# A change to a kernel

A Trainium2 kernel in raw Bass. Each change is traced through the code before it is run; then its result is given, and at the end why.

## The inputs

From the reference program:

~~~python
D_MODEL = 1024
BATCH = 1
SEQ = 1024
DEPTH = 1
DEC_BATCH = 1
DEC_SEQ = 32
PAST_LEN = 512
CHUNK = 64
D_PLE = 256
D_MIX = D_MODEL
D_A = D_MIX // 4
H_A = 4
GMLP_CHUNK = 128
D_B = D_MIX // 4
CONV_W = 3
D_C = D_MIX // 2
H_C = 4
DV_C = D_C // H_C
DK_C = DV_C // 2
GATE_RANK = 16
GATE_TAU = 16.0
D_FF = 2816
EPS = 1e-6
SPLIT_SIZES = (D_A, D_A, D_B, D_B, D_B, H_C * DK_C, H_C * DK_C, D_C, D_C, GATE_RANK)
P_TOT = sum(SPLIT_SIZES)
SPLIT_IDX = tuple(int(s) for s in np.cumsum(SPLIT_SIZES)[:-1])
kernel_name = "hybrid_streaming_gmlp_conv_gla_step"
_drawn_inputs = setup_inputs
def setup_inputs(seed: int = 0) -> dict:
    key = jax.random.key(seed)
    ks = jax.random.split(key, 32)
    def nrm(k, shape, scale=1.0):
        return jax.random.normal(k, shape, jnp.float32) * scale
    def gain(k, shape):
        return 1.0 + 0.05 * jax.random.normal(k, shape, jnp.float32)
    return {
        "x_prompt": nrm(ks[0], (BATCH, SEQ, D_MODEL)),
        "x_sample": nrm(ks[1], (DEC_BATCH, DEC_SEQ, D_MODEL)),
        "p_prompt": nrm(ks[2], (DEPTH, BATCH, SEQ, D_PLE)),
        "p_sample": nrm(ks[3], (DEPTH, DEC_BATCH, DEC_SEQ, D_PLE)),
        "state_conv": nrm(ks[4], (DEPTH, DEC_BATCH, CONV_W - 1, D_B)),
        "state_gla": nrm(ks[5], (DEPTH, DEC_BATCH, H_C, DK_C, DV_C), 0.5),
        "norm_ffn1": gain(ks[6], (DEPTH, D_MODEL)),
        "w_ffn1_gate": nrm(ks[7], (DEPTH, D_MODEL, D_FF), D_MODEL ** -0.5),
        "w_ffn1_up": nrm(ks[8], (DEPTH, D_MODEL, D_FF), D_MODEL ** -0.5),
        "w_ffn1_down": nrm(ks[9], (DEPTH, D_FF, D_MODEL), D_FF ** -0.5),
        "norm_mix": gain(ks[10], (DEPTH, D_MODEL)),
        "w_in": nrm(ks[11], (DEPTH, D_MODEL, P_TOT), D_MODEL ** -0.5),
        "w_s": nrm(ks[12], (DEPTH, H_A, GMLP_CHUNK, GMLP_CHUNK), GMLP_CHUNK ** -0.5),
        "b_s": 1.0 + 0.01 * jax.random.normal(ks[13], (DEPTH, H_A, GMLP_CHUNK), jnp.float32),
        "conv_w": nrm(ks[14], (DEPTH, CONV_W, D_B), CONV_W ** -0.5),
        "w_gate2": nrm(ks[15], (DEPTH, GATE_RANK, H_C * DK_C), GATE_RANK ** -0.5),
        "b_gate2": nrm(ks[16], (DEPTH, H_C * DK_C), 0.1),
        "gla_norm": gain(ks[17], (DEPTH, D_C)),
        "w_o": nrm(ks[18], (DEPTH, D_MIX, D_MODEL), D_MIX ** -0.5),
        "norm_ffn2": gain(ks[19], (DEPTH, D_MODEL)),
        "w_ffn2_gate": nrm(ks[20], (DEPTH, D_MODEL, D_FF), D_MODEL ** -0.5),
        "w_ffn2_up": nrm(ks[21], (DEPTH, D_MODEL, D_FF), D_MODEL ** -0.5),
        "w_ffn2_down": nrm(ks[22], (DEPTH, D_FF, D_MODEL), D_FF ** -0.5),
        "norm_ple": gain(ks[23], (DEPTH, D_MODEL)),
        "w_ple_gate": nrm(ks[24], (DEPTH, D_MODEL, D_MODEL), D_MODEL ** -0.5),
        "w_ple_proj": nrm(ks[25], (DEPTH, D_PLE, D_MODEL), D_PLE ** -0.5),
        "final_norm": gain(ks[26], (D_MODEL,)),
    }
def setup_inputs(seed=0):
    import zlib
    import numpy as np
    out = dict(_drawn_inputs(seed))
    spreads = {}
    factors = {'b_s': 8.0, 'gla_norm': 3.966, 'norm_ffn2': 3.879, 'norm_ple': 8.0}
    for name, (base, spread) in spreads.items():
        noise = np.random.default_rng([zlib.crc32(name.encode()), seed]).standard_normal(out[name].shape)
        drawn = base * np.exp(spread * noise) if base else spread * noise
        out[name] = __import__('jax').numpy.asarray(drawn.astype(out[name].dtype))
    for name, factor in factors.items():
        out[name] = (out[name] * factor).astype(out[name].dtype)
    return out
~~~

## The kernel

This version passes the check below. Parts that the changes do not touch are left out, as marked.

~~~python
from contextlib import ExitStack
import concourse.bass as bass
from concourse import mybir
P = 128
F32 = mybir.dt.float32
F32R = mybir.dt.float32r
ALU = mybir.AluOpType
ACT = mybir.ActivationFunctionType
def hybrid_trunk(nc, a, o):
    (y_prompt, y_sample, conv_prompt, gla_prompt, conv_sample, gla_sample, v_sample) = o
    depth, batch, seq, d_ple = a["p_prompt"].shape
    _, dec_batch, dec, d = a["x_sample"].shape[0:1] + a["x_sample"].shape[0:1] + a["x_sample"].shape[1:]
    assert depth == 1 and batch == 1 and dec_batch == 1
    ff = a["w_ffn1_gate"].shape[2]
    T = seq + dec
    KT = d // P
    FT = ff // P
    NB = 3
    TB = T // NB
    assert TB * NB == T and TB <= 512 and FT % 2 == 0
    NTILE = seq // P
    heads, dk, dv = a["state_gla"].shape[2:]
    L = 64
    NPAIR = heads // 2
    d_a = a["w_s"].shape[1] * 64
    rank = a["w_gate2"].shape[1]
# ... lines 27 to 32 left out
    PAIRS = FT // 2
    STEP = 6
    SET_A, SET_B = 0, 1
    uses = [0, 0]
    released = [[], []]
# ... lines 38 to 55 left out
        def down(self, j, pair=PAIRS - 1):
            return j % 2, (self.a, self.b)[j % 2] + STEP * pair + 2 + j // 2
    ffn1 = Ffn()
    g_gl = take(SET_A)
    u_gl = take_unit(g_gl)
    g_va = [take(SET_B), take(SET_A)]
    u_va = [take_unit(g) for g in g_va]
    g_z = [take(SET_B), take(SET_A)]
    g_qkv = [take((SET_B, SET_A)[i % 2]) for i in range(8)]
# ... lines 65 to 67 left out
    g_r = g_big[NTILE:] + [take((SET_B, SET_A)[i % 2]) for i in range(3)]
    u_r = u_big[NTILE:] + [take_unit(g) for g in g_r[1:]]
    g_wo = [take((SET_A, SET_B)[j % 2]) for j in range(KT)]
    u_wo = [take_unit(g) for g in g_wo]
    ffn2 = Ffn()
# ... lines 73 to 78 stand in the diff
    def at_step(value, i, add=STEP):
        return value + add * i
# ... lines 81 to 87 left out
    with ctx:
        base = (nc.sbuf_base + 63) // 64 * 64
        top = [base]
        def at(name, shape, dt=F32, offset=None):
            n = 4
            for s in shape[1:]:
                n *= s
            if offset is None:
                offset = top[0]
                top[0] += (n + 31) // 32 * 32
            return nc.alloc_sbuf_tensor_at(name, shape, dt, offset=offset)
        x = at("x", [P, KT, T])
        late = x
        xh = at("xh", [P, KT, T], F32R)
        xl = at("xl", [P, KT, T], F32R)
        wst = [at(f"wst{b}", [P, KT, P]) for b in range(2)]
        wh = [at(f"wh{b}", [P, KT, P], F32R) for b in range(2)]
        wl = [at(f"wl{b}", [P, KT, P], F32R) for b in range(2)]
        r = at("r", [P, T])
        acc = at("acc", [P, T])
        ident = at("ident", [P, P])
        ones = at("ones", [P, P])
# ... lines 110 to 115 stand in the diff
        hh = at("hh", [P, 2, T], F32R)
        hl = at("hl", [P, 2, T], F32R)
        tg = at("tg", [P, T])
        sg = at("sg", [P, T])
        sr = at("sr", [P, T])
        h32 = at("h32", [P, T])
        sq = at("sq", [P, 2, T])
# ... lines 123 to 129 left out
        xin = at("xin", [P, NTILE, d], offset=ple)
        ffn_end = max(ffn_end, ple + NTILE * d * 4)
        xin_s = tg[:, 0:d]
        diag = sq[:, 0, :]
        top[0] = phase
        mix = at("mix", [P, 12, T])
        K_, KE, V_, VA, Q_ = 0, 2, 4, 8, 10
        st_a = at("st_a", [P, 10, P])
        st_q = at("st_q", [P, heads, P])
# ... lines 139 to 143 left out
        bias = at("bias", [P, NPAIR, P])
# ... lines 145 to 148 left out
        w2 = at("w2", [P, 2 * P])
        ln = at("ln", [P, 16])
        keep_hi = at("keep_hi", [P, P])
# ... lines 152 to 158 stand in the diff
        ZW = T + 4
        zp = flat[:, 0:2 * ZW].rearrange("p (c t) -> p c t", c=2)
# ... lines 161 to 165 left out
        ps = ctx.enter_context(nc.psum_tensor("ps", [P, 8, 512], F32))
        SETS = (0, 3)
        x_dram = nc.dram_tensor("x_spill", [P, KT, T], F32).ap()
        def sem(name):
            return ctx.enter_context(nc.semaphore(name))
        w_landed = [sem(f"w_landed{b}") for b in range(2)]
        w_hi = sem("w_hi")
        w_lo = sem("w_lo")
        full = [sem("full_a"), sem("full_b")]
        free = [sem("free_a"), sem("free_b")]
        up_block = sem("up_block")
# ... lines 177 to 187 stand in the diff
        sq_added = sem("sq_added")
        rs_cols = sem("rs_cols")
# ... lines 190 to 199 left out
        spilled = sem("spilled")
        reloaded = sem("reloaded")
        ws_landed = sem("ws_landed")
        mix_in = sem("mix_in")
# ... lines 204 to 216 left out
        ke_set = sem("ke_set")
        zeroed = sem("zeroed")
        st_a_set = sem("st_a_set")
        st_q_set = sem("st_q_set")
        tile_t = sem("tile_t")
        a_full = sem("a_full")
# ... lines 223 to 226 left out
        a_bounded = sem("a_bounded")
# ... lines 228 to 252 left out
        y_lo = sem("y_lo")
# ... lines 254 to 272 left out
        def banks(s):
            return ps[:, SETS[s]:SETS[s] + NB, 0:TB]
        def over_token_tiles(eng, body):
            body(0, 0)
            body(0, 1)
            with eng.Fori(1, NTILE // 2) as p:
                body(p, 0)
                body(p, 1)
            body(NTILE // 2, 0, dec)
        def y_of(k):
            return mix[:, (VA, VA + 1, Q_, Q_ + 1, V_, V_ + 1, V_ + 2, V_ + 3)[k], :]
# ... lines 284 to 289 stand in the diff
            return t.rearrange("p (b n) -> p b n", b=NB)
        ROWS = [("norm_ffn1", KT), ("norm_mix", KT), ("norm_ffn2", KT), ("norm_ple", KT),
                ("gla_norm", heads), ("conv_w", 6), ("state_conv", 4), ("b_gate2", 2)]
        row_of, n_rows = {}, 0
# ... lines 294 to 298 left out
        def gain(norm, j):
            return cols[:, GAIN[norm] + j:GAIN[norm] + j + 1]
        def late_weights(i):
            return (COL_B + i) if i < 6 else (COL_U + i - 6)
        def wait_used(eng, n, i=0):
# ... lines 304 to 308 left out
        def _(sp):
            def load(n, src, i=0, dst=None):
                b = n % 2
                if not (isinstance(i, int) and n + STEP * i < 2):
                    sp.wait_ge(w_lo, at_step(n - 1, i))
# ... lines 314 to 321 stand in the diff
                for half in range(2):
                    n = f.unit + 4 + half
                    src = wd[0, bass.ds(i * 2 * P, 2 * P), half * 4 * P:(half + 1) * 4 * P]
                    load(n, src.rearrange("(k p) n -> p k n", p=P), i,
# ... lines 326 to 357 stand in the diff
                    for e in range(2):
                        sp.dma_start(s_in[64 * e:64 * e + 64, :, :],
                                     a["state_gla"][0, 0].rearrange("(q e) k v -> e k q v", e=2)[e]
                                     ).then_inc(mix_in, 16)
                    sp.dma_start(ws_in[:], a["w_s"][0].rearrange("h i j -> i h j")).then_inc(ws_landed, 16)
# ... lines 363 to 376 left out
            for j in range(KT):
                load(u_wo[j], column_tile(a["w_o"], slice(j * P, j * P + P)))
# ... lines 379 to 385 stand in the diff
            sp.wait_ge(state_out, 16 * N_STATE_OUT)
            sp.dma_start(pnat[:, 0:NTILE, :], a["p_prompt"][0, 0].rearrange("(t p) c -> p t c", p=P)
                         ).then_inc(p_in, 16)
            sp.dma_start(pnat[0:dec, NTILE, :], a["p_sample"][0, 0]).then_inc(p_in, 16)
            sp.dma_start(wpst[:], a["w_ple_proj"][0].rearrange("(k p) n -> p k n", p=P)).then_inc(p_in, 16)
# ... lines 391 to 398 left out
            for t in range(NTILE + 1):
# ... lines 400 to 402 left out
                else:
                    sp.dma_start(y_sample[0], y_out(t)[P - dec:P]).then_inc(outs[t % 2], 16)
            for b in range(2):
                sp.wait_ge(outs[b], 16 * ((NTILE + 2 - b) // 2))
            sp.wait_ge(state_out, 16 * N_STATE_OUT)
        @block.gpsimd
# ... lines 409 to 417 stand in the diff
                if n_h is not None:
                    pool.wait_ge(h_set, n_h)
                pool.tensor_tensor(sr[:], sg[:], r[:], ALU.mult).then_inc(g_silu_r, 1)
# ... lines 421 to 429 left out
            pool.memset(ones[:], 1.0).then_inc(ones_set, 1)
            pool.memset(eps[:], EPS).then_inc(ones_set, 1)
            pool.memset(ident[:], 0.0).then_inc(ones_set, 1)
            pool.wait_ge(ones_set, 3)
            pool.affine_select(out=ident[:], in_=ident[:], compare_op=ALU.not_equal, fill=1.0, base=0,
# ... lines 435 to 441 stand in the diff
                        ).then_inc(reset_set, 1)
# ... lines 443 to 465 left out
            pool.memset(st_q[:], 0.0).then_inc(zeroed, 1)
            pool.wait_ge(g_cum, 2)
            pool.wait_ge(ke_set, NPAIR)
            pool.wait_ge(free[SET_A], released[SET_A][g_qkv[7][1]])
# ... lines 470 to 480 stand in the diff
                pool.memset(zp[:, c, 0:2], 0.0)
                first = row_of["state_conv"] + c
# ... lines 483 to 513 left out
        def _(act):
            def split_hi(n, i=0, width=P):
                b = n % 2
# ... lines 517 to 535 stand in the diff
                               ).then_inc(r_set, 1)
                act.wait_ge(r_full, 2 * norm + 2)
                act.activation(r[:, seq:T], ps[:, 6, 0:dec], ACT.Copy).then_inc(r_set, 1)
# ... lines 539 to 574 left out
            def p_copies():
                for g in range(NROUND):
                    act.wait_ge(p_full, g + 1)
# ... lines 578 to 591 stand in the diff
                pair(i)
# ... lines 593 to 620 left out
            def mixers(p, e, w=P):
                t = 2 * p + e
                first = isinstance(t, int) and t == 0
                if first:
                    act.wait_ge(zeroed, 3)
                    act.wait_ge(free[SET_B], released[SET_B][g_qkv[0][1]])
                    act.wait_ge(free[SET_A], released[SET_A][g_qkv[1][1]])
                else:
                    act.wait_ge(o_full, t)
                for m in range(2):
                    last = act.activation(st_q[64 * m:64 * m + 64, m:heads:2, 0:w],
                                          mix[64 * m:64 * m + 64, Q_:Q_ + 2, bass.ds(t * P, w)], ACT.Copy)
                last.then_inc(st_q_set, 1)
                n = u_big[0] + 1 + e
                act.wait_ge(w_landed[n % 2], 16 * (n // 2 + 1 + p))
                act.wait_ge(full[SET_A], g_big[0][1] + t)
                act.activation(wh[n % 2][:], wst[n % 2][:], ACT.Copy).then_inc(w_hi, 1)
                act.wait_ge(tile_t, t + 1)
                if not first:
                    act.wait_ge(o_full, t)
                act.activation(v_n[0:w, :], ps[0:w, 3, :], ACT.Copy).then_inc(v_n_set, 1)
                act.wait_ge(ln_mean, t + 1)
                act.activation(ln[0:w, 8:9], ln[0:w, 7:8], ACT.Sqrt, bias=eps[0:w]).then_inc(ln_root, 1)
                act.wait_ge(o_full, t + 1)
                act.activation(mix[:, V_:V_ + heads, bass.ds(t * P, w)],
                               ps[:, 6, :].rearrange("p (h i) -> p h i", h=heads)[:, :, 0:w], ACT.Copy
                               ).then_inc(o_set, 1)
# ... lines 648 to 652 left out
            def o_root(h):
# ... lines 654 to 657 left out
                act.activation(rcol[0:dec, NTILE:NTILE + 1], ps[0:dec, 6, NTILE:NTILE + 1], ACT.Sqrt,
                               bias=eps[0:dec], scale=1.0 / dv).then_inc(orms_set, 1)
            def gate_silu(h):
                s, use = g_r[h]
# ... lines 662 to 668 stand in the diff
                elif k < 4:
# ... lines 670 to 695 left out
            for j in range(KT):
                if j < KT - 1:
                    if j > 0:
# ... lines 699 to 709 stand in the diff
            act.activation(wph[:], wpst[:], ACT.Copy).then_inc(wp_hi, 1)
            with act.Fori(1, PAIRS - 1) as i:
# ... lines 712 to 735 left out
        def _(dve):
# ... lines 737 to 746 stand in the diff
                dve.reciprocal(ricol[:, 0:NTILE], rcol[:, 0:NTILE])
                dve.reciprocal(ricol[0:dec, NTILE:NTILE + 1], rcol[0:dec, NTILE:NTILE + 1]).then_inc(*n_set[0])
# ... lines 749 to 757 left out
            def ffn(f, before, norm):
                def pair(i, first=False, last=False):
# ... lines 760 to 798 left out
                    for j in range(KT):
# ... lines 800 to 806 left out
                        dve.scalar_tensor_tensor(blocks(x[:, j, :]), banks(s), 0.5, blocks(x[:, j, :]),
                                                 ALU.mult, ALU.add).then_inc(free[s], 1)
                        if last and j > 0:
                            x_lo(norm + 1, j - 1)
# ... lines 811 to 833 stand in the diff
                pair(i)
# ... lines 835 to 839 left out
            def keep(use, slot):
                src = result(use)
                dve.tensor_tensor(blocks(mix[:, slot, :]), src, blocks(r[:]), ALU.mult
                                  ).then_inc(free[use[0]], 1)
            split_lo(u_va[0])
            finish_norm(1)
            split_lo(u_va[1])
# ... lines 847 to 853 stand in the diff
            keep(g_va[1], VA + 1)
            split_lo(u_qkv[1])
            dve.wait_ge(ws_full, 1)
            dve.tensor_copy(ws_t[:], ps[:, 6, :].rearrange("p (h i) -> p h i", h=heads)).then_inc(ws_set, 1)
            for c in range(NPAIR):
                s, use = g_z[c]
# ... lines 860 to 901 left out
            def mixers(p, e, w=P):
# ... lines 903 to 957 left out
                if not sample:
                    dve.wait_ge(o_full, t + 1)
                    dve.wait_ge(s1_set, t + 1)
                    for c in range(NPAIR):
                        last = dve.scalar_tensor_tensor(s0[:, c, :], s1[:, c, :],
                                                        decay[:, c, bass.ds(2 * t + 1, 1)],
                                                        ps[:, 7, 2 * P + c * P:3 * P + c * P],
                                                        ALU.mult, ALU.add)
                    last.then_inc(s0_set, 1)
# ... lines 967 to 974 stand in the diff
                src = result(g_r[h])
# ... lines 976 to 1033 left out
                y_part(k)
            dve.wait_ge(reloaded, 16)
# ... lines 1036 to 1047 stand in the diff
            dve.tensor_tensor(wpl[:], wpst[:], wph[:].bitcast(F32), ALU.subtract).then_inc(wp_lo, 1)
            with dve.Fori(1, PAIRS - 1) as i:
# ... lines 1050 to 1082 left out
        def _(pe):
            def mm(out, w_, x_, start, stop, skip=False):
                return pe.matmul(out, w_, x_, start=start, stop=stop)
            def wait_free(s, use, i=0):
                if isinstance(i, int) and i == 0:
                    if use > 0:
                        pe.wait_ge(free[s], released[s][use - 1])
                else:
                    step = RELEASES[s]
                    pe.wait_ge(free[s], at_step(released[s][use - 1 + STEP] - step, i, step))
            def three_passes(out, w_hi_, w_lo_, x_hi_, x_lo_, blks, start, stop):
                for w_, x_ in ((w_hi_, x_hi_), (w_hi_, x_lo_), (w_lo_, x_hi_)):
                    for blk in blks:
                        last = pe.matmul(out(blk), w_, x_[:, blk * TB:blk * TB + TB],
# ... lines 1097 to 1103 stand in the diff
                    return three_passes(lambda blk: ps[:, SETS[s] + blk, 0:TB], wh[b][:, k, :],
                                        wl[b][:, k, :], xh[:, k, :], xl[:, k, :], blks, k == 0, k == KT - 1)
                if by_block is not None:
                    for blk in range(NB):
                        for k in range(KT):
                            last = tile(k, (blk,))
                        last.then_inc(up_block if blk < NB - 1 else full[s], 1)
                    return
                for k in range(KT):
                    if ready is not None:
                        pe.wait_ge(ready[0], ready[1] + k + 1)
# ... lines 1115 to 1120 stand in the diff
                pe.wait_ge(rows_sem, rows_val)
                for t in range(NTILE + 1):
                    w = P if t < NTILE else dec
                    last = pe.matmul(ps[0:w, 6, t:t + 1], column_sums[:, t * P:t * P + w], ones[:, 0:1],
                                     start=True, stop=True)
                last.then_inc(signal, 1)
            def spread(dg, signal):
# ... lines 1128 to 1130 left out
                last.then_inc(signal, 1)
            def spread_sample(dg, signal):
# ... lines 1133 to 1139 stand in the diff
            def norm_spread_sample(norm):
                pe.wait_ge(r_set, 2 * norm + 1)
                spread_sample(diag, r_full)
            def ffn(f, before, norm, last_hooks={}):
                def pair(i, first=False, last=False):
# ... lines 1145 to 1156 stand in the diff
                    pe.wait_ge(h_set, nh + 1)
                    project(n + 3, SET_B, i, by_block=True)
                    for j in range(KT):
# ... lines 1160 to 1167 left out
                        def down(q, blks):
                            m = q * 4 + j % 4
                            return three_passes(lambda blk: ps[:, SETS[s] + blk, 0:TB], wh[b][:, m, :],
                                                wl[b][:, m, :], hh[:, q, :], hl[:, q, :], blks,
                                                q == 0, q == 1)
# ... lines 1173 to 1175 left out
                        if j == 0:
                            for blk in range(NB):
                                pe.wait_ge(h_lo, nh + 2 + blk)
                                last_mm = down(1, (blk,))
                        else:
# ... lines 1181 to 1211 stand in the diff
            pe.wait_ge(r_set, 4)
# ... lines 1213 to 1226 stand in the diff
                wait_free(s, use)
                project(u, s)
            pe.wait_ge(ws_set, 1)
            def mixers(p, e, w=P):
                t = 2 * p + e
# ... lines 1232 to 1257 stand in the diff
                pe.wait_ge(free[SET_A], released[SET_A][g_big[0][1]] - 1 + t)
# ... lines 1259 to 1316 left out
            for done_with_bank in (gm_set, va_n_set, a_bounded):
# ... lines 1318 to 1327 stand in the diff
                else:
# ... lines 1329 to 1338 left out
                pair(i)
# ... lines 1340 to 1346 stand in the diff
                    wait_free(*g_proj[0])
# ... lines 1348 to 1383 left out
    _, batch, dec, _ = inputs["p_sample"].shape
    heads, dk, dv = inputs["state_gla"].shape[2:]
# ... lines 1386 to 1393 left out
~~~

## The check

Each version is built for the chip and then run in the instruction-level simulator with its race detector on. The run must end, and the outputs must be finite and agree with the reference within bounds. A version can fail by a data race, a semaphore race, a deadlock, NaN or inf, wrong values, a read of memory that it has not written, or a refusal by the build. The simulator fills memory that was never written with NaN and refuses most reads of bytes that still belong to an earlier tile.

## Change 1, to the kernel above

~~~diff
--- before.py
+++ after.py
@@ -73,6 +73,10 @@
     g_gate = [take(SET_A) for _ in range(KT)]
     g_proj = [take(SET_B, counted=False) for _ in range(KT)]
     u_ple = [take_unit(g) for g in g_gate]
+    TILE_ENDS = [-(-(b + 1) * TB // P) for b in range(NB)]
+    BY_ACT = [1, 4, 7]
+    def xg_before(norm):
+        return KT * (norm + NB - 1) if norm > 0 else 0
     RELEASES = (STEP, STEP - 2)
     NROUND = 3
     N_STATE_OUT = 9
@@ -110,6 +114,7 @@
         rows = at("rows", [P, P])
         cols = at("cols", [P, 48])
         eps = at("eps", [P, 1])
+        ss = at("ss", [P, 9])
         rcol = at("rcol", [P, 9])
         ricol = at("ricol", [P, 9])
         phase = top[0]
@@ -152,7 +157,7 @@
         keep_lo = at("keep_lo", [P, P])
         top[0] = max(top[0], ffn_end)
         assert top[0] <= nc.sbuf_usable_end, (top[0], nc.sbuf_usable_end)
-        gl = st_a[0:rank].rearrange("p a b -> p (a b)")[:, 0:T]
+        gl = st_a[0:2 * rank].rearrange("p a b -> p (a b)")[:, 0:T]
         ws_in = st_q
         reset = acc
         flat = mix[:].rearrange("p a b -> p (a b)")
@@ -177,11 +182,15 @@
         ones_set = sem("ones_set")
         mask_set = sem("mask_set")
         small_in = sem("small_in")
-        x_in = [sem(f"x_in{i}") for i in range(3)]
+        gain_in = sem("gain_in")
+        x_in = [sem(f"x_in{i}") for i in range(NTILE + 1)]
         rows_t = sem("rows_t")
         cols_set = sem("cols_set")
         xt_full = sem("xt_full")
-        xt_done = sem("xt_done")
+        xt_dve = sem("xt_dve")
+        xt_act = sem("xt_act")
+        x_sq = sem("x_sq")
+        xh_used = sem("xh_used")
         xg_hi = sem("xg_hi")
         xg_lo = sem("xg_lo")
         sq_set = sem("sq_set")
@@ -284,6 +293,17 @@
         g_final = pnat[:].rearrange("p a b -> p (a b)")[:, 0:d]
         def y_out(t):
             return sq[:, t % 2, 0:d]
+        def x_ps(t):
+            b = 3 + 2 * (t % 2)
+            return ps[:, b:b + 2, :].rearrange("p b (j n) -> p (b j) n", n=P)
+        def rows_of(t):
+            return slice(t * P, min(t * P + P, T))
+        def wait_copied(eng, n):
+            by_act = sum(t < n for t in BY_ACT)
+            if n > by_act:
+                eng.wait_ge(xt_dve, n - by_act)
+            if by_act:
+                eng.wait_ge(xt_act, by_act)
         def fin_ps(t):
             return ps[:, 2 * (t % 2):2 * (t % 2) + 2, :]
         def blocks(t):
@@ -314,8 +334,8 @@
                 sp.dma_start(wst[b][:] if dst is None else dst, src).then_inc(w_landed[b], 16)
             def column_tile(w, cs):
                 return w[0, :, cs].rearrange("(k p) n -> p k n", p=P)
-            def load_pair(f, wg, wu, wd, i):
-                for q in range(2):
+            def load_pair(f, wg, wu, wd, i, loaded=0):
+                for q in range(loaded, 2):
                     cs = bass.ds(i * 2 * P + q * P, P)
                     load(f.unit + 2 * q, column_tile(wg, cs), i)
                     load(f.unit + 2 * q + 1, column_tile(wu, cs), i)
@@ -326,32 +346,47 @@
                          wst[n % 2][:].rearrange("p (k q) n -> p k (q n)", k=2))
             ffn_w1 = (a["w_ffn1_gate"], a["w_ffn1_up"], a["w_ffn1_down"])
             ffn_w2 = (a["w_ffn2_gate"], a["w_ffn2_up"], a["w_ffn2_down"])
-            for name, n in ROWS:
+            def load_row(name, n, signal):
                 v = a[name][0] if name != "state_conv" else a[name][0, 0]
                 v = v.rearrange("w (c p) -> (w c) p", p=P) if len(v.shape) == 2 else \
                     v.rearrange("(c p) -> c p", p=P)
-                sp.dma_start(rows[row_of[name]:row_of[name] + n, :], v).then_inc(small_in, 16)
-            xp = a["x_prompt"][0].rearrange("(t p) d -> p t d", p=P)
-            for g in range(2):
-                sp.dma_start(xin[:, 4 * g:4 * g + 4, :], xp[:, 4 * g:4 * g + 4, :]).then_inc(x_in[g], 16)
-            sp.dma_start(xin_s[0:dec, :], a["x_sample"][0]).then_inc(x_in[2], 16)
-            load_pair(ffn1, *ffn_w1, 0)
+                sp.dma_start(rows[row_of[name]:row_of[name] + n, :], v).then_inc(signal, 16)
+            def load_x(t):
+                if t < NTILE:
+                    sp.dma_start(xin[:, t, :], a["x_prompt"][0, t * P:t * P + P, :]).then_inc(x_in[t], 16)
+                else:
+                    sp.dma_start(xin_s[0:dec, :], a["x_sample"][0]).then_inc(x_in[t], 16)
+            load_x(0)
+            load_row(*ROWS[0], gain_in)
+            for t in range(1, TILE_ENDS[0]):
+                load_x(t)
+            load(ffn1.unit, column_tile(ffn_w1[0], slice(0, P)))
+            for t in range(TILE_ENDS[0], TILE_ENDS[1]):
+                load_x(t)
+            for name, n in ROWS[1:]:
+                load_row(name, n, small_in)
+            for t in range(TILE_ENDS[1], NTILE + 1):
+                load_x(t)
+            load(ffn1.unit + 1, column_tile(ffn_w1[1], slice(0, P)))
+            load_pair(ffn1, *ffn_w1, 0, loaded=1)
             with sp.Fori(1, PAIRS) as i:
                 load_pair(ffn1, *ffn_w1, i)
             load(u_gl, column_tile(a["w_in"], slice(COL_GL, COL_GL + rank)),
                  dst=wst[u_gl % 2][:, :, 0:rank])
-            for j in (KT - 2, KT - 1):
-                s, use = ffn1.down(j)
-                sp.wait_ge(free[s], released[s][use])
-            sp.dma_start(x_dram, x[:]).then_inc(spilled, 16)
             tiles = [COL_VA, COL_VA + 1, COL_Q, COL_Q + 1, COL_K, COL_K + 1, COL_V, COL_V + 1,
                      COL_V + 2, COL_V + 3] + [COL_B + i for i in range(6)] + [COL_U, COL_U + 1] + \
                     [COL_R + i for i in range(heads)]
             for i, c in enumerate(tiles):
                 load(u_va[0] + i, column_tile(a["w_in"], slice(c * P, c * P + P)))
                 if i == 0:
-                    sp.wait_ge(rs_cols, 2)
-                    sp.dma_start(w2[0:rank, :], a["w_gate2"][0]).then_inc(mix_in, 16)
+                    for j in range(KT):
+                        s, use = ffn1.down(j)
+                        sp.wait_ge(free[s], released[s][use])
+                        sp.dma_start(x_dram[:, j, :], x[:, j, :]).then_inc(spilled, 16)
+                if i == 1:
+                    sp.wait_ge(rs_cols, 1)
+                    for m in range(2):
+                        sp.dma_start(w2[m * rank:m * rank + rank, :], a["w_gate2"][0]).then_inc(mix_in, 16)
                     for h in range(heads):
                         sp.dma_start(bias[64 * (h % 2):64 * (h % 2) + 64, h // 2, :],
                                      a["b_s"][0, h:h + 1, :].broadcast_to([64, P])).then_inc(mix_in, 16)
@@ -379,7 +414,7 @@
                 if j == 0:
                     sp.wait_ge(ya_set, 2)
                     sp.wait_ge(yb_set, 2)
-                    sp.wait_ge(spilled, 16)
+                    sp.wait_ge(spilled, 16 * KT)
                     sp.dma_start(x[:], x_dram).then_inc(reloaded, 16)
             load_pair(ffn2, *ffn_w2, 0)
             sp.wait_ge(y_lo, KT)
@@ -409,9 +444,9 @@
         def _(pool):
             def add_squares(norm):
                 for j in range(1, KT):
-                    pool.wait_ge(sq_set, KT * norm + j + 1)
+                    pool.wait_ge(sq_set, KT * (norm - 1) + j + 1)
                     if j > 1:
-                        pool.wait_ge(sq_added, (KT - 1) * norm + j - 1)
+                        pool.wait_ge(sq_added, (KT - 1) * (norm - 1) + j - 1)
                     pool.tensor_tensor(acc[:], acc[:], sq[:, j % 2, :], ALU.add).then_inc(sq_added, 1)
             def silu_times_r(n_silu, n_h):
                 pool.wait_ge(g_silu, n_silu)
@@ -435,7 +470,7 @@
                                pattern=[[-1, P]], channel_multiplier=1).then_inc(ones_set, 1)
             ffn_pairs(0)
             add_squares(1)
-            pool.wait_ge(rs_cols, 2)
+            pool.wait_ge(rs_cols, 1)
             pool.memset(reset[:], 1.0).then_inc(reset_set, 1)
             pool.wait_ge(reset_set, 1)
             pool.memset(reset[:].rearrange("p (b n) -> p b n", n=dec)[:, 0:T // dec:L // dec, 0:1], 0.0
@@ -470,11 +505,13 @@
             def mixers(p, e, w=P):
                 t = 2 * p + e
                 tok = bass.ds(t * P, w)
-                first = isinstance(t, int) and t == 0
-                if not first:
+                if not (isinstance(t, int) and t == 1):
                     pool.wait_ge(a_full, t)
                 pool.tensor_copy(st_a[:, :, 0:w], mix[:, 0:10, tok]).then_inc(st_a_set, 1)
-            over_token_tiles(pool, mixers)
+            mixers(0, 1)
+            with pool.Fori(1, NTILE // 2) as p:
+                mixers(p, 0)
+                mixers(p, 1)
             pool.wait_ge(a_full, NTILE + 1)
             pool.wait_ge(free[SET_A], released[SET_A][g_big[NTILE - 1][1]])
             for c in range(2):
@@ -517,19 +554,33 @@
                 act.wait_ge(w_landed[b], 16 * (n // 2 + 1 + STEP // 2 * i))
                 wait_used(act, n, i)
                 act.activation(wh[b][:, :, 0:width], wst[b][:, :, 0:width], ACT.Copy).then_inc(w_hi, 1)
+            def x_square(t):
+                w = P if t < NTILE else dec
+                src = xin[:, t, :] if t < NTILE else xin_s[0:dec, :]
+                act.wait_ge(x_in[t], 16)
+                if t > 0:
+                    act.wait_ge(x_sq, t)
+                act.activation(sg[0:w, 0:d], src, ACT.Square, accum_out=ss[0:w, t:t + 1]).then_inc(x_sq, 1)
             def x_hi(norm, j):
                 act.activation(xh[:, j, :], x[:, j, :], ACT.Copy, scale=gain(norm, j)).then_inc(xg_hi, 1)
             def square(norm, j):
-                if j == 0 and norm > 0:
-                    act.wait_ge(rs_cols, norm)
+                if j == 0 and norm > 1:
+                    act.wait_ge(rs_cols, norm - 1)
                 if j > 2:
-                    act.wait_ge(sq_added, (KT - 1) * norm + j - 2)
+                    act.wait_ge(sq_added, (KT - 1) * (norm - 1) + j - 2)
                 act.activation(acc[:] if j == 0 else sq[:, j % 2, :], x[:, j, :], ACT.Square
                                ).then_inc(sq_set, 1)
             def finish_norm(norm):
-                act.wait_ge(rs_cols, norm + 1)
-                act.activation(rcol[:, 0:NTILE], ps[:, 6, 0:NTILE], ACT.Sqrt, bias=eps[:], scale=1.0 / d)
-                act.activation(rcol[0:dec, NTILE:NTILE + 1], ps[0:dec, 6, NTILE:NTILE + 1], ACT.Sqrt,
+                if norm == 0:
+                    for t in range(TILE_ENDS[1] - 1, NTILE + 1):
+                        x_square(t)
+                    act.wait_ge(x_sq, NTILE + 1)
+                    sums_ = ss
+                else:
+                    act.wait_ge(rs_cols, norm)
+                    sums_ = ps[:, 6, :]
+                act.activation(rcol[:, 0:NTILE], sums_[:, 0:NTILE], ACT.Sqrt, bias=eps[:], scale=1.0 / d)
+                act.activation(rcol[0:dec, NTILE:NTILE + 1], sums_[0:dec, NTILE:NTILE + 1], ACT.Sqrt,
                                bias=eps[0:dec], scale=1.0 / d).then_inc(rms_set, 1)
                 act.wait_ge(r_full, 2 * norm + 1)
                 act.activation(r[:, 0:seq].rearrange("p (b n) -> p b n", b=2), ps[:, 6:8, :], ACT.Copy
@@ -578,14 +629,24 @@
                     w = min(4 * P, T - 4 * P * g)
                     act.activation(p_t[:, :, 4 * P * g:4 * P * g + w], ps[:, 6:8, 0:w], ACT.Copy
                                    ).then_inc(p_copied, 1)
-            act.wait_ge(cols_set, 1)
-            act.wait_ge(xt_done, NTILE + 1)
-            for j in range(KT):
-                x_hi(0, j)
-                if j == 0:
+            copied = squared = 0
+            for blk in range(NB):
+                for t in range(copied, TILE_ENDS[blk]):
+                    if t in BY_ACT:
+                        act.wait_ge(xt_full, t + 1)
+                        act.activation(x[:, :, rows_of(t)], x_ps(t)[:, :, 0:rows_of(t).stop - t * P],
+                                       ACT.Copy).then_inc(xt_act, 1)
+                copied = TILE_ENDS[blk]
+                if blk == 0:
                     split_hi(ffn1.unit)
-            for j in range(KT):
-                square(0, j)
+                    act.wait_ge(cols_set, 1)
+                wait_copied(act, copied)
+                cs = slice(blk * TB, blk * TB + TB)
+                for j in range(KT):
+                    act.activation(xh[:, j, cs], x[:, j, cs], ACT.Copy, scale=gain(0, j)).then_inc(xg_hi, 1)
+                for t in range(squared, TILE_ENDS[blk] - 1 if blk < NB - 1 else squared):
+                    x_square(t)
+                    squared = t + 1
             pair = ffn(ffn1, 0, 0)
             pair(0, first=True)
             with act.Fori(1, PAIRS - 1) as i:
@@ -662,7 +723,9 @@
                 act.wait_ge(free[s], released[s][use])
                 act.activation(r_gate[:], r_gate[:], ACT.Silu).then_inc(r_silu, 1)
             def y_part(k):
-                if k == 0:
+                if k < KT - 1:
+                    act.wait_ge(xh_used, k + 1)
+                else:
                     act.wait_ge(full[g_r[3][0]], g_r[3][1] + 1)
                 if k < 2:
                     act.wait_ge(ya_set, k + 1)
@@ -699,11 +762,13 @@
                         split_hi(u_wo[j + 1])
                 else:
                     split_hi(ffn2.unit)
+                    for k in range(KT - 1):
+                        act.wait_ge(xh_used, KT - 1 + k + 1)
+                        x_hi(2, k)
                 s, use = g_wo[j]
                 act.wait_ge(free[s], released[s][use])
                 square(2, j)
-            for j in range(KT):
-                x_hi(2, j)
+            x_hi(2, KT - 1)
             pair = ffn(ffn2, PAIRS, 2, p_copies)
             pair(0, first=True)
             act.wait_ge(p_in, 48)
@@ -737,10 +802,11 @@
             def split_lo(n, i=0, width=P):
                 b = n % 2
                 dve.wait_ge(w_hi, at_step(n + 1, i))
-                dve.tensor_tensor(wl[b][:, :, 0:width], wst[b][:, :, 0:width],
+                low = wh[b][:, :, rank:2 * rank] if width == rank else wl[b][:]
+                dve.tensor_tensor(low, wst[b][:, :, 0:width],
                                   wh[b][:, :, 0:width].bitcast(F32), ALU.subtract).then_inc(w_lo, 1)
             def x_lo(norm, j):
-                dve.wait_ge(xg_hi, KT * norm + j + 1)
+                dve.wait_ge(xg_hi, xg_before(norm) + j + 1)
                 dve.scalar_tensor_tensor(xl[:, j, :], x[:, j, :], gain(norm, j), xh[:, j, :].bitcast(F32),
                                          ALU.mult, ALU.subtract).then_inc(xg_lo, 1)
             def on_diagonals(dg, n_set):
@@ -811,23 +877,29 @@
                     if last:
                         x_lo(norm + 1, KT - 1)
                 return pair
-            dve.wait_ge(rows_t, 1)
-            dve.tensor_copy(cols[:], ps[:, 7, 0:n_rows]).then_inc(cols_set, 1)
-            for t in range(NTILE + 1):
-                w = P if t < NTILE else dec
-                dve.wait_ge(xt_full, t + 1)
-                dve.tensor_copy(x[:, :, t * P:t * P + w],
-                                ps[:, 2 * (t % 2):2 * (t % 2) + 2, :].rearrange("p b (j n) -> p (b j) n", n=P)
-                                [:, :, 0:w]).then_inc(xt_done, 1)
-            for j in range(KT):
-                x_lo(0, j)
-                if j == 0:
+            copied = 0
+            for blk in range(NB):
+                for t in range(copied, TILE_ENDS[blk]):
+                    if t not in BY_ACT:
+                        dve.wait_ge(xt_full, t + 1)
+                        dve.tensor_copy(x[:, :, rows_of(t)], x_ps(t)[:, :, 0:rows_of(t).stop - t * P]
+                                        ).then_inc(xt_dve, 1)
+                    if t == 0:
+                        dve.wait_ge(rows_t, 1)
+                        dve.tensor_copy(cols[:, 0:KT], ps[:, 7, 0:KT]).then_inc(cols_set, 1)
+                copied = TILE_ENDS[blk]
+                if blk == 0:
                     split_lo(ffn1.unit)
-            for j in range(1, KT):
-                dve.wait_ge(sq_set, j + 1)
-                if j > 1:
-                    dve.wait_ge(sq_added, j - 1)
-                dve.tensor_tensor(acc[:], acc[:], sq[:, j % 2, :], ALU.add).then_inc(sq_added, 1)
+                wait_copied(dve, copied)
+                cs = slice(blk * TB, blk * TB + TB)
+                for j in range(KT):
+                    dve.wait_ge(xg_hi, KT * blk + j + 1)
+                    if blk == 0 and j == 0:
+                        dve.wait_ge(cols_set, 1)
+                    dve.scalar_tensor_tensor(xl[:, j, cs], x[:, j, cs], gain(0, j), xh[:, j, cs].bitcast(F32),
+                                             ALU.mult, ALU.subtract).then_inc(xg_lo, 1)
+            dve.wait_ge(rows_t, 2)
+            dve.tensor_copy(cols[:, KT:n_rows], ps[:, 7, KT:n_rows]).then_inc(cols_set, 1)
             pair = ffn(ffn1, 0, 0)
             pair(0, first=True)
             with dve.Fori(1, PAIRS - 1) as i:
@@ -847,7 +919,7 @@
             dve.wait_ge(r_set, 4)
             s, use = g_gl
             dve.wait_ge(full[s], use + 1)
-            dve.tensor_tensor(blocks(gl), banks(s)[0:rank], blocks(r[0:rank]), ALU.mult
+            dve.tensor_tensor(blocks(gl), banks(s)[0:2 * rank], blocks(r[0:2 * rank]), ALU.mult
                               ).then_inc(free[s], 1)
             split_lo(u_qkv[0])
             keep(g_va[0], VA)
@@ -967,8 +1039,8 @@
                     dve.wait_ge(full[SET_A], g_big[0][1] + 1 + t)
                     dve.tensor_tensor(blocks(late[:, bass.ds(t, 1), :].rearrange("p a n -> p (a n)")),
                                       banks(SET_A), blocks(r[:]), ALU.mult).then_inc(free[SET_A], 1)
-            dve.wait_ge(spilled, 16)
-            dve.wait_ge(mix_in, 16 * 7)
+            dve.wait_ge(spilled, 16 * KT)
+            dve.wait_ge(mix_in, 16 * 8)
             dve.wait_ge(mask_set, 6)
             over_token_tiles(dve, mixers)
             def scale_r(h):
@@ -1036,12 +1108,15 @@
             for j in range(KT):
                 if 0 < j < KT - 1:
                     split_lo(u_wo[j + 1])
+                if j == KT - 1:
+                    split_lo(ffn2.unit)
+                    for k in range(KT - 2):
+                        x_lo(2, k)
                 src = result(g_wo[j])
                 dve.tensor_tensor(blocks(x[:, j, :]), src, blocks(x[:, j, :]), ALU.add
                                   ).then_inc(free[g_wo[j][0]], 1)
-            split_lo(ffn2.unit)
-            for j in range(KT):
-                x_lo(2, j)
+            for k in range(KT - 2, KT):
+                x_lo(2, k)
             pair = ffn(ffn2, PAIRS, 2)
             pair(0, first=True)
             dve.wait_ge(wp_hi, 1)
@@ -1097,7 +1172,7 @@
                                          start=start and w_ is w_hi_ and x_ is x_hi_,
                                          stop=stop and w_ is w_lo_)
                 return last
-            def project(n, s, i=0, ready=None, hooks={}, by_block=None):
+            def project(n, s, i=0, ready=None, hooks={}, by_block=None, tell_used=False):
                 pe.wait_ge(w_lo, at_step(n + 1, i))
                 b = n % 2
                 def tile(k, blks):
@@ -1115,6 +1190,8 @@
                     last = tile(k, range(NB))
                     if k == KT - 1:
                         last.then_inc(full[s], 1)
+                    elif tell_used:
+                        last.then_inc(xh_used, 1)
                     if k in hooks:
                         hooks[k]()
             def sums(column_sums, rows_sem, rows_val, signal):
@@ -1133,7 +1210,7 @@
                 pe.matmul(ps[:, 6, 0:dec], ones[0:dec, :], dg[0:dec, seq:T], start=True, stop=True
                           ).then_inc(signal, 1)
             def norm_sums(norm):
-                sums(acc, sq_added, (KT - 1) * (norm + 1), rs_cols)
+                sums(acc, sq_added, (KT - 1) * norm, rs_cols)
             def norm_spread(norm):
                 pe.wait_ge(diag_set, norm + 1)
                 spread(diag, r_full)
@@ -1145,12 +1222,14 @@
                     k = before + i
                     nh = (1 + NB) * k
                     n = f.unit
-                    wait_free(SET_A, f.a, i)
-                    project(n, SET_A, i, (xg_lo, KT * norm) if first else None,
-                            {3: lambda: norm_sums(norm)} if first else last_hooks if last else {})
+                    if not (first and norm == 0):
+                        wait_free(SET_A, f.a, i)
+                        project(n, SET_A, i, (xg_lo, xg_before(norm)) if first else None,
+                                {6: lambda: norm_sums(norm)} if first else last_hooks if last else {})
                     wait_free(SET_B, f.b, i)
+                    at_k = (6, 7) if norm == 0 else (2, 5)
                     project(n + 1, SET_B, i, None,
-                            {0: lambda: norm_spread(norm), 4: lambda: norm_spread_sample(norm)}
+                            {at_k[0]: lambda: norm_spread(norm), at_k[1]: lambda: norm_spread_sample(norm)}
                             if first else {})
                     wait_free(SET_A, f.a + 1, i)
                     project(n + 2, SET_A, i)
@@ -1181,31 +1260,60 @@
                             last_mm = down(1, range(NB))
                         last_mm.then_inc(full[s], 1)
                 return pair
-            pe.wait_ge(ones_set, 4)
-            pe.wait_ge(small_in, 16 * len(ROWS))
-            pe.transpose(ps[:, 7, 0:n_rows], rows[0:n_rows, :], ident[0:n_rows, 0:n_rows]).then_inc(rows_t, 1)
-            for t in range(NTILE + 1):
-                if t % 4 == 0:
-                    pe.wait_ge(x_in[t // 4], 16)
+            def x_tile(t):
+                pe.wait_ge(x_in[t], 16)
                 if t > 1:
-                    pe.wait_ge(xt_done, t - 1)
+                    wait_copied(pe, t - 1)
                 w = P if t < NTILE else dec
                 src = xin[:, t, :] if t < NTILE else xin_s[0:dec, :]
                 for j in range(KT):
-                    last = pe.transpose(ps[:, 2 * (t % 2) + j // 4, j % 4 * P:j % 4 * P + w],
-                                        src[:, j * P:j * P + P], ident[0:w, 0:w])
+                    last = pe.transpose(x_ps(t)[:, j, 0:w], src[:, j * P:j * P + P], ident[0:w, 0:w])
                 last.then_inc(xt_full, 1)
-            pe.wait_ge(xt_done, NTILE + 1)
+            def rows_as_columns(n):
+                pe.transpose(ps[:, 7, 0:n], rows[0:n, :], ident[0:n, 0:n]).then_inc(rows_t, 1)
+            pe.wait_ge(ones_set, 4)
+            x_tile(0)
+            pe.wait_ge(gain_in, 16)
+            rows_as_columns(KT)
+            for t in range(1, TILE_ENDS[0] + 1):
+                x_tile(t)
+            pe.wait_ge(w_lo, 1)
+            for blk in range(NB):
+                for k in range(KT):
+                    pe.wait_ge(xg_lo, KT * blk + k + 1)
+                    last = three_passes(lambda blk: ps[:, blk, 0:TB], wh[0][:, k, :], wl[0][:, k, :],
+                                        xh[:, k, :], xl[:, k, :], (blk,), k == 0, k == KT - 1)
+                if blk < NB - 1:
+                    for t in range((TILE_ENDS[0] + 1, TILE_ENDS[1])[blk], (TILE_ENDS[1], NTILE + 1)[blk]):
+                        x_tile(t)
+            last.then_inc(full[SET_A], 1)
+            pe.wait_ge(small_in, 16 * (len(ROWS) - 1))
             pe.wait_ge(cols_set, 1)
+            rows_as_columns(n_rows)
+            wait_copied(pe, NTILE + 1)
+            pe.wait_ge(cols_set, 2)
             pair = ffn(ffn1, 0, 0)
             pair(0, first=True)
             with pe.Fori(1, PAIRS - 1) as i:
                 pair(i)
             pair(PAIRS - 1, last=True)
+            def project_rank(n, s):
+                pe.wait_ge(w_lo, n + 1)
+                for k in range(KT):
+                    pe.wait_ge(xg_lo, xg_before(1) + k + 1)
+                    for x_ in (xh, xl):
+                        for blk in range(NB):
+                            last = pe.matmul(ps[0:2 * rank, SETS[s] + blk, 0:TB], wh[n % 2][:, k, 0:2 * rank],
+                                             x_[:, k, blk * TB:blk * TB + TB],
+                                             start=k == 0 and x_ is xh, stop=k == KT - 1 and x_ is xl)
+                    if k == KT - 1:
+                        last.then_inc(full[s], 1)
+                    if k == 6:
+                        norm_sums(1)
             wait_free(*g_gl)
-            project(u_gl, SET_A, 0, (xg_lo, KT), {3: lambda: norm_sums(1)})
+            project_rank(u_gl, SET_A)
             wait_free(*g_va[0])
-            project(u_va[0], SET_B, hooks={0: lambda: norm_spread(1), 4: lambda: norm_spread_sample(1)})
+            project(u_va[0], SET_B, hooks={1: lambda: norm_spread(1), 4: lambda: norm_spread_sample(1)})
             wait_free(*g_va[1])
             project(u_va[1], SET_A)
             pe.wait_ge(ws_masked, 1)
@@ -1213,14 +1321,14 @@
             for h in range(heads):
                 last = pe.transpose(ps[:, 6, h * P:h * P + P], ws_in[:, h, :], ident[:])
             last.then_inc(ws_full, 1)
-            pe.wait_ge(mix_in, 16 * 7)
+            pe.wait_ge(mix_in, 16 * 8)
             s, use = g_gl
             pe.wait_ge(free[s], released[s][use])
             for c in range(NPAIR):
                 s, use = g_z[c]
                 wait_free(s, use)
                 for blk in range(NB):
-                    last = pe.matmul(ps[:, SETS[s] + blk, 0:TB], w2[0:rank, c * P:c * P + P],
+                    last = pe.matmul(ps[:, SETS[s] + blk, 0:TB], w2[0:2 * rank, c * P:c * P + P],
                                      gl[:, blk * TB:blk * TB + TB], start=True, stop=True)
                 last.then_inc(full[s], 1)
             for u, (s, use) in zip(u_qkv, g_qkv):
@@ -1232,26 +1340,38 @@
                 first = isinstance(t, int) and t == 0
                 sample = w < P
                 nblk = 1 if sample else 2
-                pe.wait_ge(st_a_set, t + 1)
+                if first or sample:
+                    stat = mix[:, 0:10, t * P:t * P + w]
+                else:
+                    stat = st_a[:]
+                    pe.wait_ge(st_a_set, t)
+                def attention():
+                    pe.wait_ge(st_q_set, t + 1)
+                    if first:
+                        pe.wait_ge(free[SET_B], released[SET_B][g_qkv[6][1]])
+                        pe.wait_ge(ke_set, NPAIR)
+                    else:
+                        pe.wait_ge(a_bounded, t)
+                    for h in range(heads):
+                        last = pe.matmul(ps[0:w, 5, h * P:h * P + w], stat[:, K_ + h // 2, 0:w],
+                                         st_q[:, h, 0:w], start=True, stop=True)
+                    last.then_inc(a_full, 1)
                 if first:
-                    pe.wait_ge(free[SET_B], released[SET_B][g_qkv[6][1]])
+                    attention()
                 else:
                     pe.wait_ge(gm_set, t)
                     pe.wait_ge(va_n_set, t)
+                for c in range(2):
+                    pe.transpose(ps[0:w, 4, c * P:c * P + P], stat[:, KE + c, :], ident[:])
+                for c in range(2):
+                    pe.transpose(ps[0:w, 4, 2 * P + c * P:3 * P + c * P], stat[:, VA + c, :], ident[:])
                 for h in range(heads):
-                    pe.transpose(ps[:, 3, h * P:h * P + P], st_a[:, V_ + h, :], ident[:])
-                for c in range(2):
-                    pe.transpose(ps[:, 4, c * P:c * P + P], st_a[:, KE + c, :], ident[:])
-                for c in range(2):
-                    last = pe.transpose(ps[:, 4, 2 * P + c * P:3 * P + c * P], st_a[:, VA + c, :], ident[:])
+                    if first and h == heads - 1:
+                        pe.wait_ge(free[SET_A], released[SET_A][g_qkv[7][1]])
+                    last = pe.transpose(ps[0:w, 3, h * P:h * P + P], stat[:, V_ + h, :], ident[:])
                 last.then_inc(tile_t, 1)
-                pe.wait_ge(st_q_set, t + 1)
                 if not first:
-                    pe.wait_ge(a_bounded, t)
-                for h in range(heads):
-                    last = pe.matmul(ps[0:w, 5, h * P:h * P + w], st_a[:, K_ + h // 2, 0:w],
-                                     st_q[:, h, 0:w], start=True, stop=True)
-                last.then_inc(a_full, 1)
+                    attention()
                 n = u_big[0] + e
                 b = n % 2
                 pe.wait_ge(w_lo, n + 1 + 2 * p)
@@ -1318,10 +1438,10 @@
                 pe.wait_ge(done_with_bank, NTILE + 1)
             for h in range(1, heads):
                 wait_free(*g_r[h])
-                project(u_r[h], g_r[h][0], hooks=r_hooks[h - 1])
+                project(u_r[h], g_r[h][0], hooks=r_hooks[h - 1], tell_used=h == heads - 1)
             for j in range(KT):
                 wait_free(*g_wo[j])
-                project(u_wo[j], g_wo[j][0], 0, (y_lo, 0) if j == 0 else None)
+                project(u_wo[j], g_wo[j][0], 0, (y_lo, 0) if j == 0 else None, tell_used=j == KT - 1)
             def p_round(g):
                 if g == 0:
                     pe.wait_ge(p_in, 48)
@@ -1340,7 +1460,7 @@
             pair(PAIRS - 1, last=True)
             for j in range(KT):
                 wait_free(*g_gate[j])
-                project(u_ple[j], SET_A, 0, (xg_lo, KT * 3) if j == 0 else None,
+                project(u_ple[j], SET_A, 0, (xg_lo, xg_before(3)) if j == 0 else None,
                         {2: lambda: norm_sums(3), 5: lambda: norm_spread(3),
                          6: lambda: norm_spread_sample(3)} if j == 0 else {})
                 if j == 0:
~~~

### Trace

**Step 1. Hunks in order.**
- Constants: TILE_ENDS, BY_ACT, xg_before.
- SBUF: new `ss` [P,9]; `gl` grows from 16 to 32 partitions of st_a.
- Semaphores: gain_in, nine x_in, xt_dve/xt_act for xt_done, x_sq, xh_used.
- Helpers: x_ps (banks 3-4 or 5-6), rows_of, wait_copied.
- SP: x per tile, norm_ffn1 row first, spill of x per j (8 DMAs), w2 loaded twice.
- Pool: norm counts shift by one; tile 0 and the sample tile no longer go to st_a.
- ACT: x_square into sg/ss, three-block startup, xh_used waits, x_hi(2,k) earlier.
- DVE: low half of the rank weights into wh[16:32], three-block startup, earlier x_lo(2,k).
- PE: blocked first projection, project_rank, K=32 gate product, reordered mixers, moved hooks.

**Step 2. Constants.** T=1056, TB=352. `-(-(b+1) * TB // P)` is -(−352//128)=3, then 6, then 9. xg_before gives 0, 24, 32, 40. Norm 0 increments xg_hi and xg_lo 3·8=24 times, each later norm 8. These agree.

**Step 3. Startup for deadlock.** PE runs x_tile(0), transposes the rows, then tiles 1, 2, 3. Tile 2 needs wait_copied(1): xt_dve>=1. Tile 3 needs wait_copied(2): xt_dve>=1, xt_act>=1. DVE copies tile 0, waits rows_t 1 (already behind x_tile(0) and gain_in), then tile 2. ACT copies tile 1, splits unit 0, waits cols_set 1 and wait_copied(3). DVE does split_lo, so PE's w_lo>=1 is met. PE block 0 needs xg_lo 1..8, which DVE gives without more PE work. Then tiles 4 and 5: tile 5 needs wait_copied(4), three DVE copies (0,2,3); tile 3 was already transposed, so DVE copies it at the start of block 1. Block 1 then runs, and tiles 6, 7, 8 need at most xt_dve>=5 (0,2,3,5,6) and xt_act>=2. DVE does 6 then 8, ACT 7. No cycle. SP's first blocking wait is for unit 2, w_lo>=1, after every x DMA is issued.

**Step 4. Startup for races.** Does tile t overwrite a PSUM bank being read? x_ps alternates 3-4 and 5-6, and t waits for t−2's copy. The projection is in banks 0-2, the rows in bank 7, so no bank is shared. Block 0 reads x columns 0..351, tiles 0-2; tile 3 starts at 384. Block 1 ends at 703 and tile 6 starts at 768. Bank 7 is rewritten only after `pe.wait_ge(cols_set, 1)`. PE enters pair 0 after wait_copied(9) and cols_set 2, so banks 3-6 and 7 are free; later gains reach ACT through PE's results.

**Step 5. Squares for norm 0.** ACT does t=0,1 after block 0, 2..4 after block 1, and finish_norm does range(5,9). Nine columns of ss are written, column 8 on 32 partitions, and the read is `sums_[0:dec, NTILE:NTILE + 1]`. x_sq>=9 precedes the Sqrt. xin_s is tg: can DVE overwrite tg before x_square(8)? tg's writers are left out, but a scaled gate needs r, and r_set follows x_square(8) on ACT. sg is written by ACT in a chain of x_sq waits. The placement of `ple` is left out; xin itself is unchanged. eps reaches ACT by ones_set through PE's xt_full.

**Step 6. Norm counts.** Norm 0 has no norm_sums, since project(n) is skipped for it. Norms 1, 2, 3 give rs_cols 1, 2, 3; finish_norm waits rs_cols>=norm. sq_set counts 8(norm−1)+…, sq_added 7·norm. Pool's `rs_cols, 1` and SP's both mean norm 1, as 2 did. Hook 6 of project_rank waits sq_added>=7, which depends on ACT and Pool. For norm 0, the spread at hooks 6 and 7 of unit 1 needs diag_set, fed by ACT's squares without PE. The ffn bodies are left out, but the same wait sat at hook 0, earlier in that unit.

**Step 7. First project and hooks.** The PE preamble ends with `last.then_inc(full[SET_A], 1)` where last is block 2's final matmul, since no x_tile follows and x_tile's last is local. Each block starts its own bank, so first_mm clearing a 2 KiB bank, as the Trainium skill's PSUM page states, touches no other sum.

**Step 8. Rank gate.** wh[:, k, 0:16] holds the high part and 16:32 the low. DVE writes the latter after w_hi, which ACT gave after the buffer was free. Output is 32 partitions, summed over xh and xl with one start and one stop. gl rows 0-15 and 16-31 meet identical copies of w2, so K=32 yields the sum (hi+lo)(xh+xl). mix_in is 2+2+4=8 DMAs, and both waits say 8. All w2 bytes read, 0:32, are written.

**Step 9. Spill.** Each j waits its own release, then DMAs x[:, j, :]. It comes after load(u_va[0]), with u_gl already loaded, so nothing PE needs is withheld. Late writes and the reload wait 16·KT, the total, so no partial count is trusted.

**Step 10. Mixers.** For t=0 PE reads mix directly. Attention waits st_q_set, free B of qkv[6] and ke_set; K comes from qkv 2 and 3. V..V+2 are qkv 4..6, covered by qkv[6] in DVE order; V+3 waits free A of qkv[7] before its transpose. Bank 5 and banks 3-4 are SET_B, freed. ACT overwrites V of tile 0 only after o_full 1, later on PE. Tile 1: Pool copies to st_a with st_a_set 1, and PE waits 1. Tile 2: Pool waits a_full 2, and tile 1's attention is its last read of st_a. Tile 7: st_a_set 7. Is gl still read when Pool writes tile 1? `pool.wait_ge(g_cum, 2)` follows the z products.

The sample reads mix[:, 0:10, 1024:1056]. zp covers slots 0, 1 and the first 8 words of slot 2, but Pool waits a_full 9, and the sample's attention follows its transposes. Output is ps[0:32]; ACT reads ps[0:w, 3, :] and writes v_n[0:w]. DVE's readers of bank 4 are left out.

**Step 11. xh_used.** u_r[3] gives 7 increments, u_wo[7] 7 more. y_part(k) waits k+1 for k<7, and full for 7. A tile's three passes finish in program order, so xh and xl slot k are both free at that count. x_hi(2,k) waits 8+k; x[:, k] is final because ACT waited that release in iteration k. Could DVE at j=7 hang? It needs xg_hi 38, so xh_used 13, so PE k=5 of u_wo[7]; its weights were split at j=6 and its bank freed at j=5. ACT's split_hi(ffn2.unit) precedes these and needs only u_wo[6]. No cycle. DVE's x_lo then follows xg_hi.

**Step 12. Space and legality.** ss adds 64 bytes; the total cannot be formed. Every PSUM access is by PE, ACT or DVE; GpSimd only touches SBUF. ACT's accumulator output is a documented form; whether it overwrites ss is not stated in so many words.

**Step 13. Weighing.** No fault was found. The riskiest access is PE's direct read of mix in tiles 0 and 8, closed by the qkv[6], ke_set and qkv[7] waits and by Pool's wait on a_full 9. Unseen ffn and mixer lines leave some doubt. The forecast is that the version passes.

Verdict before the run: it passes the check (chance of passing: 80 in 100).

### Result

The version passed the check.

## Why change 1 passed

A near version deadlocked:

~~~text
DeadlockException: Deadlock detected!
simulate(): machine quiescent with 42 timeline(s) still parked — deadlock:
  core 0 I-124: parked on SemWait { wait: SyncWait { sync_type: semaphore, id: 103, ant_name: Some("w_lo"), wait_mode: sem_ge_imm, wait_value: Some(2), wait_reg: None }, receive_overhead_ns: 0 }
  core 0 I-1526: parked on SemWait { wait: SyncWait { sync_type: semaphore, id: 124, ant_name: Some("xt_full"), wait_mode: sem_ge_imm, wait_value: Some(9), wait_reg: None }, receive_overhead_ns: 7 }
[cut]
~~~

From that version to this one:

~~~diff
--- before.py
+++ after.py
@@ -1285,5 +1285,5 @@
                                         xh[:, k, :], xl[:, k, :], (blk,), k == 0, k == KT - 1)
                 if blk < NB - 1:
-                    for t in range(TILE_ENDS[blk] + 1, (TILE_ENDS[1], NTILE + 1)[blk]):
+                    for t in range((TILE_ENDS[0] + 1, TILE_ENDS[1])[blk], (TILE_ENDS[1], NTILE + 1)[blk]):
                         x_tile(t)
             last.then_inc(full[SET_A], 1)
~~~

The near version broke the tile count in PE's startup. The range `(TILE_ENDS[0] + 1, TILE_ENDS[1])[blk]` starts at 4 for blk 0 and 6 for blk 1. With the ends 6 and 9, PE transposes tiles 4, 5 and then 6, 7, 8. With tiles 0 to 3 before, `xt_full` gets nine increments, and DVE's wait for tile 8 is `t + 1` = 9.

The near version began at `TILE_ENDS[blk] + 1`: 4 for blk 0, right because tile 3 was already done, but 7 for blk 1, so tile 6 was skipped. Only eight increments exist. DVE takes tile 7's increment as tile 6's (`xt_full` 7), ACT takes tile 8's as tile 7's (8), and the wait for 9 never ends, as I-1526 shows. I-124, parked on `w_lo` 2, is likely SP's load of unit 3: DVE splits unit 1 only after the startup it is stuck in.

The rule comes from the code: a counting semaphore raised by 1 each time needs at least as many increments as the highest wait. In the passing version, copies also match their tiles, with `wait_copied(pe, t - 1)` guarding the reused banks.

The trace in hindsight. The forecast was right. Step 3 decided it: it ran the startup by hand with tiles 4 and 5 after block 0 and "tiles 6, 7, 8" after block 1, which the range gives, though the range itself was not quoted. Recounted, tile 8 needs `xt_dve` 5 and `xt_act` 2, as stated. Steps 5, 6 and 10 left tg's writers, ffn bodies and bank 4's DVE readers open because those lines are left out, and step 12 left the space total and the overwrite of `ss` open. The pass settles these for the build and simulator; the chip was not run.

To carry over. When a loop that feeds a counting semaphore is split into pieces around other work, list the indices of every piece and check that they cover each index once and reach the highest waited value; an offset right for the first piece may skip an index in the next.
